# A change to a kernel

A Trainium2 kernel in Tile for eight cores. Each change is traced through the code before it is run; then its result is given, and at the end why.

## The inputs

From the reference program:

~~~python
D_MODEL = 1024
BATCH = 1
SEQ = 512
DEPTH = 1
HEAD_DIM = 64
NSA_HEADS = D_MODEL // (2 * HEAD_DIM)
NSA_KV_GROUPS = max(1, NSA_HEADS // 4)
NSA_HPG = NSA_HEADS // NSA_KV_GROUPS
NSA_CMP_LEN = 32
NSA_CMP_STRIDE = 16
NSA_CMP_HID = 128
NSA_SEL_BLOCK = 64
NSA_SEL_TOP = 16
NSA_WINDOW = 512
NSA_Q_CHUNK = 64
MOBA_HEADS = D_MODEL // (2 * HEAD_DIM)
MOBA_BLOCK = 256
MOBA_TOP = 3
MOBA_Q_CHUNK = 32
N_EXPERTS = 32
TOP_K = 4
D_FF = 1024
SWIGLU_LIMIT = 7.0
SWIGLU_ALPHA = 1.702
MOE_BLOCK = 128
EPS = 1e-6
NEG = -1e30
FORCE_SCORE = 1e4
NSA_W = NSA_HEADS * HEAD_DIM
NSA_KV_W = NSA_KV_GROUPS * HEAD_DIM
MOBA_W = MOBA_HEADS * HEAD_DIM
MIX_W = NSA_W + MOBA_W
IN_WIDTHS = (NSA_W, NSA_KV_W, NSA_KV_W, NSA_KV_W, NSA_KV_W, NSA_KV_W, NSA_KV_W,
             3 * NSA_HEADS, MOBA_W, MOBA_W, MOBA_W)
IN_W = sum(IN_WIDTHS)
kernel_name = 'hybrid_nsa_moba_moe_block'
_gather_blocks = jax.vmap(jax.vmap(lambda blocks, idx: blocks[idx]))
_drawn_inputs = setup_float32
def setup_float32(seed: int = 0) -> dict:
    key = jax.random.key(0)
    ks = jax.random.split(key, 21)
    n = jax.random.normal
    f32 = jnp.float32
    D = D_MODEL
    return {
        'x': n(ks[0], (BATCH, SEQ, D), f32),
        'c': n(ks[1], (BATCH, D), f32),
        'ada_w': n(ks[2], (DEPTH, D, 6 * D), f32) * (0.5 * D ** -0.5),
        'ada_b': n(ks[3], (DEPTH, 6 * D), f32) * 0.01,
        'ln1_g': 1.0 + 0.01 * n(ks[4], (DEPTH, D), f32),
        'ln2_g': 1.0 + 0.01 * n(ks[5], (DEPTH, D), f32),
        'w_in': n(ks[6], (DEPTH, D, IN_W), f32) * D ** -0.5,
        'nsa_q_gain': 1.0 + 0.01 * n(ks[7], (DEPTH, HEAD_DIM), f32),
        'nsa_k_gain': 1.0 + 0.01 * n(ks[8], (DEPTH, HEAD_DIM), f32),
        'nsa_cmp_pos': 0.1 * n(ks[9], (DEPTH, 2, NSA_CMP_LEN, HEAD_DIM), f32),
        'nsa_cmp_w1': n(ks[10], (DEPTH, 2, NSA_CMP_LEN * HEAD_DIM, NSA_CMP_HID), f32) * (NSA_CMP_LEN * HEAD_DIM) ** -0.5,
        'nsa_cmp_w2': n(ks[11], (DEPTH, 2, NSA_CMP_HID, HEAD_DIM), f32) * NSA_CMP_HID ** -0.5,
        'moba_q_gain': 1.0 + 0.01 * n(ks[12], (DEPTH, HEAD_DIM), f32),
        'moba_k_gain': 1.0 + 0.01 * n(ks[13], (DEPTH, HEAD_DIM), f32),
        'w_out': n(ks[14], (DEPTH, MIX_W, D), f32) * MIX_W ** -0.5,
        'router_w': n(ks[15], (DEPTH, D, N_EXPERTS), f32) * D ** -0.5,
        'router_b': 0.01 * n(ks[16], (DEPTH, N_EXPERTS), f32),
        'exp_w1': n(ks[17], (DEPTH, N_EXPERTS, D, 2 * D_FF), f32) * D ** -0.5,
        'exp_b1': 0.01 * n(ks[18], (DEPTH, N_EXPERTS, 2 * D_FF), f32),
        'exp_w2': n(ks[19], (DEPTH, N_EXPERTS, D_FF, D), f32) * D_FF ** -0.5,
        'exp_b2': 0.01 * n(ks[20], (DEPTH, N_EXPERTS, D), f32),
    }
def setup_float32(seed=0):
    import zlib
    import numpy as np
    out = dict(_drawn_inputs(seed))
    spreads = {}
    factors = {'ada_b': 3.58,
     'ln1_g': 8.0,
     'ln2_g': 4.694,
     'nsa_q_gain': 8.0,
     'nsa_k_gain': 8.0,
     'nsa_cmp_pos': 4.675,
     'moba_q_gain': 8.0,
     'moba_k_gain': 8.0,
     'router_b': 4.72,
     'exp_b1': 24.57,
     'exp_b2': 64.0}
    for name, (base, spread) in spreads.items():
        noise = np.random.default_rng([zlib.crc32(name.encode()), seed]).standard_normal(out[name].shape)
        drawn = base * np.exp(spread * noise) if base else spread * noise
        out[name] = jnp.asarray(drawn.astype(out[name].dtype))
    for name, factor in factors.items():
        out[name] = (out[name] * factor).astype(out[name].dtype)
    return out
def setup_inputs():
    return {k: jnp.asarray(v).astype(jnp.bfloat16) for k, v in setup_float32(0).items()}
~~~

## The kernel

This version passes the check below. Parts that the changes do not touch are left out, as marked.

~~~python
import numpy as np
import ml_dtypes
from contextlib import ExitStack
from concourse import bass, mybir
BF = mybir.dt.bfloat16
F32 = mybir.dt.float32
FH = mybir.dt.float16
I32 = mybir.dt.int32
ACT = mybir.ActivationFunctionType
ALU = mybir.AluOpType
AX = mybir.AxisListType
DEP = mybir.DependencyInfo(mybir.DependencyClass.Sync, mybir.DependencyReason.DATA)
GROUP = [list(range(8))]
ALL8 = ("core_a", "core_b", "hbm")
S, D, DFF, NE, EPC = 512, 1024, 1024, 32, 4
NEG = -30000.0
CAP = 128
C_ID, C_MQ, C_TRI, C_IOTA, C_CMQ, C_SEL16, C_SEL = 0, 128, 256, 384, 512, 636, 652
C_N = 908
KA = 3 * 512 + 31
WC = 579
def input_shard_spec():
    return {
        "exp_w1": (None, ALL8, None, None),
        "exp_b1": (None, ALL8, None),
        "exp_w2": (None, ALL8, None, None),
    }
def _consts():
    c = np.zeros((128, C_N), np.float32)
    p = np.arange(128)[:, None]
    f = np.arange(128)[None, :]
    c[:, C_ID:C_ID + 128] = p == f
    c[:, C_MQ:C_MQ + 128] = np.where(f <= p, 0, NEG)
# ... lines 34 to 36 left out
    for i in range(4):
        t = i * 128 + p
        c[:, C_CMQ + 31 * i:C_CMQ + 31 * i + 31] = np.where(16 * n[None, :] + 31 <= t, 0, NEG)
    c[:, C_SEL16:C_SEL16 + 16] = np.arange(16)[None, :] == p % 16
    m = np.arange(64)[None, :]
    for i in range(4):
        c[:, C_SEL + 64 * i:C_SEL + 64 * i + 64] = m == i * 16 + (p % 16)
# ... lines 44 to 62 left out
class Arena:
    def __init__(self, pool, start, size):
        self.pool, self.at, self.end = pool, start, start + size
    def tile(self, shape, dt, name):
        n = mybir.dt.size(dt)
        for s in shape[1:]:
            n *= s
        n = (n + 31) // 32 * 32
        assert self.at + n <= self.end, (name, self.at, n, self.end)
        t = self.pool.tile(shape, dt, name=name, offset=self.at)
        self.at += n
        return t
def kernel(tc, ins, outs):
    nc = tc.nc
    out = outs[0]
    cin = nc.inline_tensor(_consts(), name="kc_consts")
    qa_np, ka_np = _aug()
    qa_in = nc.inline_tensor(qa_np, name="kc_qaug")
    ka_in = nc.inline_tensor(ka_np, name="kc_kaug")
    pid = nc.sync.partition_id()
    pidg = nc.gpsimd.partition_id()
    KB = 1024
    E0 = 24 * KB
    W0 = 80 * KB
    NS = 6
    X0 = 176 * KB
    with ExitStack() as es:
        M = es.enter_context(tc.sbuf_pool(name="M", bufs=1))
        PS = es.enter_context(tc.psum_pool(name="PS", bufs=8))
        nb = [0]
        def bank(shape, dt=F32, name="bk"):
            nb[0] += 1
            return PS.tile(shape, dt, name=f"{name}{nb[0]}", tag="b")
        R0 = Arena(M, 0, E0)
        E = Arena(M, E0, W0 - E0)
        def slot_arena(i, n=1):
            return Arena(M, W0 + 16 * KB * i, 16 * KB * n)
        ident_t = R0.tile([128, 128], BF, "ident_t")
        C = R0.tile([128, C_N], BF, "C")
        ones = R0.tile([128, 128], BF, "ones")
        blk = R0.tile([128, 128], BF, "blk")
        identh = R0.tile([128, 128], FH, "identh")
        identf = R0.tile([128, 128], F32, "identf")
        epsn = {n: R0.tile([128, 1], F32, f"eps{n}") for n in (D, 64)}
        one1 = R0.tile([1, 1], FH, "one1")
        x2p = R0.tile([64, D], F32, "x2p")
        x2T = R0.tile([128, 8, 64], FH, "x2T")
        g2b = R0.tile([128, D], FH, "g2b")
        gown = R0.tile([64, NE + 1], FH, "gown")
        gn_ = R0.tile([64, NE], FH, "gn_")
        rg = R0.tile([128, 4], F32, "rg")
        GoT = R0.tile([NE, 64], FH, "GoT")
        b2s = R0.tile([NE, D], BF, "b2s")
        mod2 = R0.tile([128, 8, 4], FH, "mod2")
        m2r = R0.tile([32, 128], FH, "m2r")
        h2all = [R0.tile([128, 4, D // 2], FH, f"h2all{j}") for j in range(2)]
        gall = R0.tile([128, 4, NE + 1], FH, "gall")
        ge = R0.tile([128, 4, EPC], F32, "ge")
        mk = R0.tile([128, 4, EPC], BF, "mk")
        slot = R0.tile([128, 4, EPC], F32, "slot")
        cnti = R0.tile([1, EPC], I32, "cnti")
        ident = ident_t[:]
        EL = Arena(M, X0, 16 * KB)
        PR = EL.tile([128, 4, D], FH, "PR")
        ada1 = EL.tile([128, 8, 256], BF, "ada1")
        wo = EL.tile([128, D], BF, "wo")
        xown = EL.tile([64, D], BF, "xown")
        win = E.tile([128, 8, WC], BF, "win")
        hT = E.tile([128, 8, S], FH, "hT")
        xt = E.tile([128, 4, D], BF, "xt")
        cw1 = [E.tile([128, 8, 128], BF, f"cw1{c}") for c in range(2)]
        wog = E.tile([128, D], FH, "wog")
        c8 = E.tile([8, 128], BF, "c8")
        cw2 = E.tile([128, 2, 64], BF, "cw2")
        gn = E.tile([3, 128], BF, "gn")
        lng = E.tile([16, 128], BF, "lng")
        posr = E.tile([8, 128], BF, "posr")
        adab = E.tile([1, 768], BF, "adab")
        rw = E.tile([128, 8, NE], BF, "rw")
        rb = E.tile([1, NE], BF, "rb")
        b1r = R0.tile([128, 128], BF, "b1r")
        rwf = E.tile([128, 8, NE], F32, "rwf")
        qTT = E.tile([68, 2 * S], FH, "qTT")
        kTT = E.tile([68, KA], FH, "kTT")
        V = E.tile([128, 4, 195], FH, "V")
        one128 = E.tile([128, 1], F32, "one128")
        gates = E.tile([128, 4, 3], F32, "gates")
        pha = E.tile([128, 8, 64], FH, "pha")
        kcS = E.tile([128, S], FH, "kcS")
        cT = E.tile([128, 8], FH, "cT")
        cf = E.tile([128, 8], F32, "cf")
        ce = E.tile([128, 8], F32, "ce")
        mine1 = E.tile([128, 2], FH, "mine1")
        mine2 = E.tile([128, 4], FH, "mine2")
        mod1 = E.tile([128, 8, 2], FH, "mod1")
        ss = E.tile([128, 4], F32, "ss")
        rs = E.tile([128, 4], F32, "rs")
        lnT = E.tile([128, 16], F32, "lnT")
        gnT = E.tile([128, 3], F32, "gnT")
        posT = E.tile([128, 8], FH, "posT")
        aT = E.tile([128, 8], F32, "aT")
        bT = E.tile([128, 8], F32, "bT")
        A2T = E.tile([128, 8], F32, "A2T")
        cst = E.tile([64, NE], F32, "cst")
        sh2b = E.tile([64, D], FH, "sh2b")
        sh2T = E.tile([128, 8], F32, "sh2T")
        ea = E.at
        h, g = pid, pid // 4
        lh, dh = pid % 4 // 2, pid % 2
        lhg, dhg = pidg % 4 // 2, pidg % 2
        big = []
        def load(dst, src, depth=4, **kw):
            ins_ = nc.sync.dma_start(dst, src, **kw)
            if len(big) >= depth:
                tc.add_manual_dep(ins_.ins, big[-depth].ins.name, DEP, reason="shallow queue")
            big.append(ins_)
        nc.sync.dma_start(c8[:], ins["c"].rearrange("o (k p) -> (o k) p", p=128))
        nc.scalar.dma_start(ident_t[:], cin[:, C_ID:C_ID + 128])
        nc.scalar.dma_start(lng[0:8, :], ins["ln1_g"].rearrange("o (k p) -> (o k) p", p=128))
        nc.scalar.dma_start(lng[8:16, :], ins["ln2_g"].rearrange("o (k p) -> (o k) p", p=128))
        av = ins["ada_w"].rearrange("l (k p) c -> (l p) k c", p=128)
        for k in range(0, 8, 4):
            load(ada1[:, k:k + 4, :], av[:, k:k + 4, bass.ds(pid * 256, 256)])
        nc.gpsimd.dma_start(adab[:, 0:256], ins["ada_b"][:, bass.ds(pidg * 256, 256)])
        nc.gpsimd.dma_start(adab[:, 256:768], ins["ada_b"][:, bass.ds(pidg * 512 + 2048, 512)])
        xv = ins["x"].rearrange("b (i p) d -> (b p) i d", p=128)
        for i in range(4):
            load(xt[:, i, :], xv[:, i, :])
        load(C[:], cin[:, :])
        wv = ins["w_in"].rearrange("l (k p) c -> (l p) k c", p=128)
        cols = [(0, h * 64, 64), (64, h * 64 + 1304, 64), (256, g * 64 + dh * 32 + 512, 32), (288, g * 64 + dh * 32 + 640, 32),
                (320, h * 64 + 1816, 64), (128, g * 64 + 768, 64), (192, g * 64 + 1024, 64), (384, g * 64 + 896, 64), (448, g * 64 + 1152, 64),
                (512, h * 64 + 2328, 64), (576, h * 3 + 1280, 3)]
        def load_cw1():
            for c in range(2):
                cv_ = ins["nsa_cmp_w1"][0, c].rearrange("(h j q e d) n -> q h e d j n", h=2, j=8, q=2, e=2)
                for q in range(2):
                    r = 64 * q + 32 * c
                    load(cw1[c][r:r + 32, :, :], cv_[q, bass.ds(lh, 1), bass.ds(dh, 1)].rearrange("h e d j n -> (h e d) j n"))
        for n_, (dst, src, n) in enumerate(cols):
            if n_ == 5:
                load_cw1()
            load(win[:, :, dst:dst + n], wv[:, :, bass.ds(src, n)], allow_slow_non_contiguous=True)
        pieces = []
        def load_piece():
            n = len(pieces)
            e, part = divmod(n, 3)
            t = slot_arena(n % NS).tile([128, 8, 1024], BF, f"w{n}")
            w1 = ins["exp_w1"][0, e].rearrange("(k p) f -> p k f", p=128)
            w2 = ins["exp_w2"][0, e].rearrange("(k p) f -> p k f", p=128)
            src = (w1[:, :, 0:1024], w1[:, :, 1024:2048], w2)[part]
            if n == 11:
# ... lines 215 to 222 left out
        def late_loads():
            ada2 = late["ada2"] = Arena(M, E0 + 9280 + 8 * KB, 8 * KB).tile([128, 8, 512], BF, "ada2")
            for k in range(0, 8, 2):
                load(ada2[:, k:k + 2, :], av[:, k:k + 2, bass.ds(pid * 512 + 2048, 512)])
            wov = ins["w_out"].rearrange("l (s q p) c -> (l s) q p c", s=2, p=64)
            for s in range(2):
                load(wo[64 * s:64 * s + 64, :], wov[s, bass.ds(pid, 1)].rearrange("q p c -> (q p) c"))
            for _ in range(NS):
                load_piece()
        MAN = {mybir.EngineType.PE, mybir.EngineType.Activation, mybir.EngineType.DVE, mybir.EngineType.Pool}
# ... lines 233 to 247 left out
        for c in range(2):
            for q in range(2):
                r = 64 * q + 32 * (1 - c)
                nc.gpsimd.memset(cw1[c][r:r + 32, :, :], 0.0)
        nc.vector.memset(one128[:], 1.0)
        for r, c, nme in ((0, 0, "nsa_q_gain"), (0, 64, "moba_q_gain"), (1, 0, "nsa_k_gain"), (1, 64, "nsa_k_gain"),
                          (2, 0, "moba_k_gain"), (2, 64, "moba_k_gain")):
            nc.gpsimd.dma_start(gn[r:r + 1, c:c + 64], ins[nme][:, :])
        ea2 = ea + 2 * KB
        assert ea2 + 7 * KB <= W0, ea2
        wt = ones[:].unsqueeze(1).to_broadcast([128, 4, 128])
        pw = bank([128, S], name="pw")
        def warm(n):
            for _ in range(n):
                nc.tensor.matmul(pw[:].rearrange("p (a b) -> p a b", a=4), ones[:], wt, start=True, stop=True)
        def rsq(dst, src, n, p=128):
            nc.scalar.activation(dst, src, ACT.Ln, bias=epsn[n][0:p])
            nc.scalar.activation(dst, dst, ACT.Exp, scale=-0.5)
        warm(6)
        pt = bank([128, 8], BF)
        nc.tensor.transpose(pt[:], c8[:], ident[0:8, 0:8])
# ... lines 269 to 275 left out
        def mod_part(w, off, mine, mod, n, sem):
            pm = bank([128, n])
            for c in range(n):
                for k in range(8):
                    nc.tensor.matmul(pm[:, c:c + 1], w[:, k, 128 * c:128 * c + 128], cT[:, k:k + 1], start=k == 0, stop=False)
                nc.tensor.matmul(pm[:, c:c + 1], adab[0:1, off + 128 * c:off + 128 * c + 128], one1[:], start=False, stop=True)
            nc.vector.tensor_copy(mine[:], pm[:])
            return cc.remote_dma_broadcast_einops(mod[:], mine[:], remote_sem=sem, repeat="R p c -> S p R c")
        warm(2)
        inc_mod1 = mod_part(ada1, 0, mine1, mod1, 2, s_mod1)
        warm(6)
        for c in range(2):
            pv_ = ins["nsa_cmp_pos"][0, c].rearrange("(h j q) d -> q h j d", h=2, q=2)
            for q in range(2):
                r = 64 * q + 32 * c
                nc.gpsimd.dma_start(posr[:, r:r + 32], pv_[q, bass.ds(lhg, 1), :, bass.ds(dhg * 32, 32)].rearrange("h j d -> (h j) d"))
        cc.wait_inc(s_mod1, inc_mod1, acquire=[mod1[:]])
        junk = [hT[:, 2 * b:2 * b + 2, :].rearrange("p a s -> p (a s)") for b in range(2)]
# ... lines 294 to 302 left out
        rsq(rs[:], ss[:], D)
        warm(3)
        dx = [Arena(M, ea2 + KB * 5 + 256 * i, 256).tile([128, 128], FH, f"dx{i}") for i in range(4)]
        for i in range(4):
            nc.vector.tensor_scalar(dx[i][:], identh[:], rs[:, i:i + 1], 32.0, ALU.mult, ALU.mult)
        def ln1_chunk(k):
            ptx = bank([128, S], name="ptx")
            for i in range(4):
                nc.tensor.matmul(ptx[:, 128 * i:128 * i + 128], xt[:, i, 128 * k:128 * k + 128], dx[i][:], start=True, stop=True)
            if k % 2:
                nc.scalar.activation(hT[:, k, :], ptx[:], ACT.Identity, bias=bT[:, k:k + 1], scale=aT[:, k:k + 1])
            else:
                nc.vector.tensor_scalar(hT[:, k, :], ptx[:], aT[:, k:k + 1], bT[:, k:k + 1], ALU.mult, ALU.add)
        nc.gpsimd.dma_start(qTT[64:68, :], qa_in[bass.ds(pidg, 1), :, :].rearrange("o r t -> (o r) t"))
        nc.gpsimd.dma_start(kTT[64:68, :], ka_in[:, :])
        nc.gpsimd.dma_start(cw2[:], ins["nsa_cmp_w2"].rearrange("l c p d -> p (l c) d"))
        vp, ap = nc.vector.partition_id(), nc.scalar.partition_id()
        lv, la = vp % 4 // 2 * 16, ap % 4 // 2 * 16
        W = 495
        qT = [qTT[:, 512 * a:512 * a + 512] for a in range(2)]
        kT = [kTT[:, 512 * a:512 * a + 512] for a in range(3)]
        kTc = kTT[:, 1536:1567]
        class Normed:
            def __init__(self, n, cols, outs_, gi):
                self.outs, self.gi, self.rows, self.cols = outs_, gi, 64 * len(outs_), cols
                self.pz = bank([self.rows, S], name="pz")
                ar = Arena(M, ea2 + 3 * KB * (n % 2), 3 * KB)
                self.sq = ar.tile([self.rows, S], BF, f"sq{n}")
                self.rr = ar.tile([self.rows, S], F32, f"rr{n}")
            def mm(self, k0, k1):
                for k in range(k0, k1):
                    nc.tensor.matmul(self.pz[:], win[:, k, self.cols:self.cols + self.rows], hT[:, k, :], start=k == 0, stop=k == 7)
            def square(self):
                nc.scalar.activation(self.sq[:], self.pz[:], ACT.Square)
            def root(self):
                rows = self.rows
                pss = bank([rows, S], name="pss")
                nc.tensor.matmul(pss[:], blk[0:rows, 0:rows], self.sq[:], start=True, stop=True)
                rsq(self.rr[:], pss[:], 64, rows)
            def scale(self):
                for b, dst in enumerate(self.outs):
                    if dst is None:
                        continue
                    r = slice(64 * b, 64 * b + 64)
                    nc.vector.scalar_tensor_tensor(dst[0:64, :], self.pz[r, :], gnT[r, self.gi:self.gi + 1], self.rr[r, :], ALU.mult, ALU.mult)
        nA = Normed(0, 0, (qT[0], qT[1]), 0)
        for k in range(10):
            if k < 8:
                ln1_chunk(k)
            if k >= 2:
                nA.mm(k - 2, k - 1)
        late_loads()
        pt = bank([128, 3], BF)
        nc.tensor.transpose(pt[:], gn[:], ident[0:3, 0:3])
        pt2 = bank([128, 8], BF)
        nc.tensor.transpose(pt2[:], posr[:], ident[0:8, 0:8])
        nA.square()
        nc.vector.tensor_copy(gnT[:], pt[:])
        nc.vector.tensor_scalar_mul(gnT[:, 1:3], gnT[:, 1:3], 8.0)
        nc.vector.tensor_copy(posT[:], pt2[:])
        nc.vector.tensor_copy(identf[:], ident)
        nC = Normed(1, 256, (None, kT[2]), 2)
        nC.mm(0, 4)
        nA.root()
        nC.mm(4, 8)
        nA.scale()
        nC.square()
        nB = Normed(2, 128, (kT[0], kT[1]), 1)
        nB.mm(0, 3)
        nC.root()
        nB.mm(3, 8)
        pz = nC.pz
        nc.vector.tensor_copy(kcS[0:64, 0:W], pz[0:64, bass.ds(lv, W)])
        nC.scale()
        nc.scalar.copy(kcS[64:128, 0:W], pz[0:64, bass.ds(la + 1, W)])
        nB.square()
        def vproj(i):
            pB = bank([128, 195], name="pB")
            for k in range(8):
                nc.tensor.matmul(pB[:], hT[:, k, 128 * i:128 * i + 128], win[:, k, 384:579], start=k == 0, stop=k == 7)
            nc.scalar.copy(V[:, i, :], pB[:])
        vproj(0)
        ph = [bank([128, 32], name="ph") for _ in range(2)]
        for c in range(2):
            for j in range(8):
                nc.tensor.matmul(ph[c][:, 0:31], cw1[c][:, j, :], kcS[:, 2 * j:2 * j + 481:16], start=j == 0, stop=j == 7)
            for j in range(8):
                nc.tensor.matmul(ph[c][:, 31:32], cw1[c][:, j, :], posT[:, j:j + 1], start=j == 0, stop=j == 7)
        CA = Arena(M, ea2 + 6 * KB, W0 - ea2 - 6 * KB)
        phs = CA.tile([128, 64], FH, "phs")
        for c in range(2):
            nc.vector.tensor_copy(phs[:, 32 * c:32 * c + 32], ph[c][:])
        inc_pha = cc.remote_dma_broadcast_einops(pha[:], phs[:], remote_sem=s_pha, repeat="R p c -> S p R c")
        nc.gpsimd.dma_start(rw[:], ins["router_w"].rearrange("l (k p) e -> (l p) k e", p=128))
        nc.gpsimd.dma_start(rb[:], ins["router_b"][:, :])
        for i in range(4):
            nc.gpsimd.dma_start(xown[16 * i:16 * i + 16, :], ins["x"][0, bass.ds(pidg * 16 + 128 * i, 16), :])
        gf = gates[:]
        m2 = mod2[:].rearrange("p r c -> p (r c)")
        def spread(off, j):
            pb = bank([128, 512], name="pb")
            for k in range(4):
                r = off + 4 * j + k
                nc.tensor.matmul(pb[:, 128 * k:128 * k + 128], identh[0:32, r:r + 1].to_broadcast([32, 128]), m2r[:], start=True, stop=True)
            return slice(512 * j, 512 * j + 512), pb
        AT = Arena(M, ea, 2 * KB)
        oT = AT.tile([128, 4, 128], FH, "oT")
        st = AT.tile([128, 4, 16], F32, "st")
        sd = AT.tile([128, 4, 31], F32, "sd")
        PTR = [ea2 + 4 * KB, ea2 + 5 * KB, E0, E0 + KB]
        Pp = Arena(M, E0 + 9280, 8 * KB).tile([128, 4, D], FH, "Pp")
        vcA = CA.tile([31, 64], FH, "vcA")
        hx = R0.tile([128, 64], F32, "hx")
        gx = R0.tile([128, 2, 31], F32, "gx")
        gu = R0.tile([128, 2, 31], F32, "gu")
        hid = CA.tile([128, 2, 31], FH, "hid")
        kcq = R0.tile([31, 64], F32, "kcq")
        kss = CA.tile([31, 1], F32, "kss")
        kcn = CA.tile([31, 64], FH, "kcn")
        att = ((qT[1], kT[2], 2), (qT[0], kT[0], 0), (qT[0], kT[1], 1))
        items = [(3, 0), (2, 0), (1, 0), (0, 0), (3, 1), (3, 2), (2, 1), None, (2, 2), (1, 1), (1, 2), (0, 1), (0, 2)]
        N = len(items)
        Ps, PTs, pos_, pss_, pts_ = {}, {}, {}, {}, {}
        poT = bank([128, 4, 128], name="poT")
        begun = set()
        def stage_s(n):
            if items[n] is None:
                psc = pss_[n] = bank([128, 4, 31], name="psc")
                nc.tensor.matmul(psc[:].rearrange("p i n -> p (i n)"), ident, C[:, C_CMQ:C_CMQ + 124], start=True, stop=False, skip_group_check=True)
                for i in range(4):
                    nc.tensor.matmul(psc[:, i, :], qT[0][:, 128 * i:128 * i + 128], kTc, start=False, stop=i == 3, skip_group_check=True)
            else:
                i, a = items[n]
                q, k, _ = att[a]
                w = 128 * (i + 1)
                ps = pss_[n] = bank([128, w], name="ps")
                nc.tensor.matmul(ps[:], q[:, 128 * i:128 * i + 128], k[:, 0:w], start=True, stop=False, skip_group_check=True)
                nc.tensor.matmul(ps[:, w - 128:w], ident, C[:, C_MQ:C_MQ + 128], start=False, stop=True, skip_group_check=True)
        def stage_max(n):
            ps = pss_[n]
            if items[n] is None:
                nc.vector.tensor_reduce(st[:, :, 3], ps[:], AX.X, ALU.max)
                nc.vector.tensor_scalar_max(st[:, :, 3], st[:, :, 3], -20000.0)
                nc.vector.tensor_tensor(sd[:], ps[:], st[:, :, 3:4].to_broadcast([128, 4, 31]), ALU.subtract)
            else:
                i, a = items[n]
                nc.vector.tensor_reduce(st[:, i, a:a + 1], ps[:], AX.X, ALU.max, negate=True)
        def stage_exp(n):
            ar = Arena(M, ea2 + KB * (n % 4), KB)
            ps = pss_.pop(n)
            if items[n] is None:
                P = ar.tile([128, 4, 31], FH, f"P{n}")
                nc.scalar.activation(P[:], sd[:], ACT.Exp)
            else:
                i, a = items[n]
                P = ar.tile([128, 128 * (i + 1)], FH, f"P{n}")
                nc.scalar.activation(P[:], ps[:], ACT.Exp, bias=st[:, i, a:a + 1], accum_out=st[:, i, 4 + a:5 + a])
            Ps[n] = P
        def stage_rc(n):
            if items[n] is None:
                nc.vector.tensor_reduce(st[:, :, 7], Ps[n][:], AX.X, ALU.add)
                nc.vector.tensor_scalar_max(st[:, :, 7], st[:, :, 7], 1e-20)
                nc.vector.reciprocal(st[:, :, 11], st[:, :, 7])
                nc.vector.tensor_mul(st[:, :, 11], st[:, :, 11], gates[:, :, 0])
            else:
                i, a = items[n]
                nc.vector.reciprocal(st[:, i, 8 + a:9 + a], st[:, i, 4 + a:5 + a])
        def stage_norm(n):
            P = Ps[n]
            if items[n] is None:
                nc.vector.tensor_mul(P[:], P[:], st[:, :, 11:12].to_broadcast([128, 4, 31]))
            else:
                i, a = items[n]
                rc = st[:, i, 8 + a:9 + a]
                if a:
                    nc.vector.tensor_scalar(P[:], P[:], rc, gates[:, i, a:a + 1], ALU.mult, ALU.mult)
                else:
                    nc.vector.tensor_scalar_mul(P[:], P[:], rc)
        def stage_t(n):
            P = Ps.pop(n)
            rows, w = (31, 512) if items[n] is None else (128, 128 * (items[n][0] + 1))
            ptp = pts_[n] = bank([rows, w], FH, "ptp")
            for j in range(w // 128):
                src = P[:, j, :] if items[n] is None else P[:, 128 * j:128 * j + 128]
                nc.tensor.transpose(ptp[:, 128 * j:128 * j + 128], src, identh[:])
        def stage_copy(n):
            ptp = pts_.pop(n)
            PT = PTs[n] = Arena(M, PTR[n % 4], KB).tile(list(ptp.shape), FH, f"PT{n}")
            if n in DVE_COPY:
                nc.vector.tensor_copy(PT[:], ptp[:])
            else:
                nc.scalar.copy(PT[:], ptp[:])
        def first(rows):
            r = rows not in begun
            begun.add(rows)
            return r
        def stage_pv(n):
            PT = PTs.pop(n)
            if items[n] is None:
                nc.tensor.matmul(poT[0:64, :, :].rearrange("p i t -> p (i t)"), vcA[:], PT[:], start=first(0), stop=True, skip_group_check=True)
                return
            i, a = items[n]
            r = 0 if a else 64
            for j in range(i + 1):
                nc.tensor.matmul(poT[r:r + 64, i, :], V[:, j, 64 * att[a][2]:64 * att[a][2] + 64], PT[:, 128 * j:128 * j + 128], start=first(r), stop=j == i, skip_group_check=True)
        def fin_a(i):
            nc.vector.tensor_copy(oT[:, i, :], poT[:, i, :])
        def fin_b(i):
            for j in range(2):
                sl = slice(512 * j, 512 * j + 512)
                pp = bank([128, 512], name="pp")
                nc.tensor.matmul(pp[:], oT[:, i, :], wog[:, sl], start=True, stop=True)
                if j or i >= 2:
                    nc.scalar.copy(Pp[:, i, sl], pp[:])
                else:
                    nc.vector.tensor_copy(Pp[:, i, sl], pp[:])
            o_sent.append(cc.remote_dma_broadcast_einops(PR[:, i, :], Pp[:, i, :], remote_sem=s_pr, rearrange="R (S t) c -> S (R t) c"))
        def cmp0():
            cc.wait_inc(s_pha, inc_pha, acquire=[pha[:]])
            pg4 = pha[:, bass.ds(pidg // 4 * 4, 4), :]
            for d in range(3):
                nc.gpsimd.tensor_add(hx[:], pg4[:, d + 1, :], pg4[:, 0, :] if d == 0 else hx[:])
            for c in range(2):
                nc.gpsimd.tensor_scalar(gx[:, c, :], hx[:, 32 * c:32 * c + 31], hx[:, 32 * c + 31:32 * c + 32], None, ALU.add)
            nc.gpsimd.tensor_mul(gu[:], gx[:], gx[:])
            nc.gpsimd.tensor_scalar(gu[:], gu[:], 0.044715, 1.0, ALU.mult, ALU.add)
            nc.gpsimd.tensor_mul(gu[:], gu[:], gx[:])
            nc.gpsimd.tensor_scalar(gu[:], gu[:], -2.0 * 0.7978845608028654, 43.0, ALU.mult, ALU.min)
        def cmp1():
            nc.scalar.activation(gu[:], gu[:], ACT.Exp)
            nc.scalar.activation(gu[:], gu[:], ACT.Ln, bias=one128[:])
            nc.scalar.activation(gu[:], gu[:], ACT.Exp, scale=-1.0)
            nc.gpsimd.tensor_mul(hid[:], gu[:], gx[:])
        def cmp2():
            pk = pos_["pk"] = bank([31, 2, 64], name="pk")
            for c in range(2):
                nc.tensor.matmul(pk[:, c, :], hid[:, c, :], cw2[:, c, :], start=True, stop=True)
            nc.scalar.activation(kcq[:], pk[:, 0, :], ACT.Square, accum_out=kss[:])
            rsq(kss[:], kss[:], 64, 31)
            nc.vector.tensor_copy(vcA[:], pk[:, 1, :])
        def cmp3():
            pk = pos_["pk"]
            nc.vector.tensor_scalar_mul(kcn[:], pk[:, 0, :], kss[:])
        def cmp4():
            pkt = bank([64, 31], FH, "pkt")
            nc.tensor.transpose(pkt[:], kcn[:], identh[0:31, 0:31])
            nc.vector.tensor_scalar_mul(kTc[0:64, :], pkt[:], gnT[0:64, 1:2])
        def mod_a():
            cc.wait_inc(s_mod2, pos_["m2"], acquire=[mod2[:]])
            pm2 = bank([32, 128], FH, "pm2")
            nc.tensor.transpose(pm2[:], m2, identh[:])
            nc.vector.tensor_copy(m2r[:], pm2[:])
            nc.gpsimd.tensor_scalar(A2T[:], m2[:, 16:24], 1.0, 32.0, ALU.add, ALU.mult)
            nc.gpsimd.tensor_mul(A2T[:], A2T[:], lnT[:, 8:16])
            nc.gpsimd.tensor_copy(sh2T[:], m2[:, 8:16])
        def mod_b(j):
            sl, pb = spread(0, j)
            nc.vector.tensor_mul(wog[:, sl], pb[:], wo[:, sl])
        def mod_c():
            nc.gpsimd.tensor_copy(rwf[:], rw[:])
            nc.gpsimd.dma_start(b1r[0:64, :], ins["exp_b1"].rearrange("l e (c p) -> (l e c) p", p=128))
            nc.gpsimd.dma_start(b2s[:], ins["exp_b2"].rearrange("l e d -> (l e) d"))
        def mod_d(j):
            sl, pb = spread(8, j)
            (nc.vector.tensor_copy, nc.scalar.copy)[j](sh2b[:, sl], pb[0:64, :])
        def mod_e():
            pcs = bank([64, NE], name="pcs")
            for k in range(8):
                nc.tensor.matmul(pcs[:], sh2T[:, k:k + 1].to_broadcast([128, 64]), rwf[:, k, :], start=k == 0, stop=False)
            nc.tensor.matmul(pcs[:], ones[0:1, 0:64], rb[:], start=False, stop=True)
            nc.vector.tensor_copy(cst[:], pcs[:])
        def mod2_mm(half):
            w = late["ada2"]
            if not half:
                pos_["pm"] = bank([128, 4], name="pm")
            pm = pos_["pm"]
            for c in (2 * half, 2 * half + 1):
                for k in range(8):
                    nc.tensor.matmul(pm[:, c:c + 1], w[:, k, 128 * c:128 * c + 128], cT[:, k:k + 1], start=k == 0, stop=False)
                nc.tensor.matmul(pm[:, c:c + 1], adab[0:1, 256 + 128 * c:384 + 128 * c], one1[:], start=False, stop=True)
            if half:
                nc.vector.tensor_copy(mine2[:], pm[:])
                pos_["m2"] = cc.remote_dma_broadcast_einops(mod2[:], mine2[:], remote_sem=s_mod2, repeat="R p c -> S p R c")
        def gate_exp():
            nc.gpsimd.tensor_scalar(gf, V[:, :, 192:195], -1.0, 80.0, ALU.mult, ALU.min)
            nc.scalar.activation(gf, gf, ACT.Exp)
            nc.vector.tensor_scalar_add(gf, gf, 1.0)
            nc.vector.reciprocal(gf, gf)
        DVE_COPY = {9, 10, 11, 12}
        c_step = {items[n]: n + 5 for n in range(N)}
        extra = {0: [cmp0, lambda: vproj(1)], 1: [nB.root, lambda: vproj(2)], 2: [nB.scale, lambda: vproj(3)], 3: [cmp1, lambda: mod2_mm(0)],
                 4: [lambda: mod2_mm(1), gate_exp, cmp2], 5: [cmp3], 6: [cmp4], 9: [mod_a], 10: [lambda: mod_b(0), mod_c], 11: [lambda: mod_b(1)]}
        free = 0
        for i in (3, 2, 1, 0):
            s0 = max(free, c_step[(i, 2)], c_step[None])
            for d, f in enumerate((fin_a, fin_b)):
                extra.setdefault(s0 + d, []).append(lambda i=i, f=f: f(i))
            free = s0 + 1
        o_sent = []
        def at(f, n):
            if 0 <= n < N:
                f(n)
        for n in range(max(max(extra), N + 5) + 1):
            at(stage_s, n)
            at(stage_max, n - 1)
            at(stage_rc, n - 2)
            at(stage_t, n - 3)
            at(stage_copy, n - 4)
            at(stage_exp, n - 1)
            at(stage_norm, n - 2)
            at(stage_pv, n - 5)
            warm((0, 0, 1, 1, 1, 2, 2, 2, 1)[n] if n < 9 else 1)
            for f in extra.get(n, []):
                f()
        L = Arena(M, E0, 9280 + 8 * KB)
        x2a = L.tile([128, 8, 64], F32, "x2a")
        h2x = L.tile([64, D], FH, "h2x")
        sq2 = L.tile([128, 8, 64], BF, "sq2")
        x2h = L.tile([128, 8, 64], FH, "x2h")
        r2 = L.tile([64, 1], F32, "r2")
        lg = L.tile([64, NE], F32, "lg")
        m8 = L.tile([64, 8], F32, "m8")
        nm = L.tile([64, 1], F32, "nm")
        ex = L.tile([64, NE], F32, "ex")
        gs = L.tile([64, 1], F32, "gs")
        px2 = [bank([128, 4, 64], name="px2") for _ in range(2)]
        for k in range(8):
            nc.tensor.matmul(px2[k // 4][:, k % 4, :], xown[:, 128 * k:128 * k + 128], ident[0:64, 0:64], start=k % 4 == 0, stop=False, skip_group_check=True)
        mod_d(0)
        mod_d(1)
        mod_e()
        warm(10)
        cc.wait_inc(s_pr, sum(o_sent), acquire=[PR[:]])
        for i in (3, 2, 1, 0):
# ... lines 637 to 641 left out
        for b in (1, 0):
            nc.vector.tensor_mul(x2a[:, kh[b], :], px2[b][:], A2T[:, kh[b]].unsqueeze(2).to_broadcast([128, 4, 64]))
        warm(3)
        pss = bank([64, 1], name="pss2")
        for k in range(8):
            nc.tensor.matmul(pss[:], sq2[:, k, :], ones[:, 0:1], start=k == 0, stop=k == 7)
        rsq(r2[:], pss[:], D, 64)
        pl = bank([64, NE], name="pl")
        for n, k in enumerate((4, 5, 6, 7, 0, 1, 2, 3)):
            nc.tensor.matmul(pl[:], x2a[:, k, :], rwf[:, k, :], start=n == 0, stop=n == 7)
        nc.scalar.copy(x2h[:], x2a[:])
        warm(1)
        pts = []
        for j in range(2):
# ... lines 656 to 663 left out
        for b in range(2):
            nc.scalar.copy(x2T[:, kh[b], :], px2[b][:])
        def h2_half(j):
            nc.vector.scalar_tensor_tensor(h2x[:, 512 * j:512 * j + 512], pts[j][:].rearrange("p k n -> p (k n)"), r2[:],
                                           sh2b[:, 512 * j:512 * j + 512], ALU.mult, ALU.add)
# ... lines 669 to 677 left out
        for j in range(2):
            sl, pb = spread(24, j)
            nc.scalar.copy(g2b[:, sl], pb[:])
        px = bank([64, 8, 128], FH, name="pt3")
        for k in range(8):
            nc.tensor.transpose(px[:, k, :], x2T[:, k, :], identh[:])
        warm(3)
        cc.wait_inc(s_g, inc_g, acquire=[gall[:]])
        nc.scalar.preload_act_table_set("silu_and_others")
        E = Arena(M, E0, W0 - E0)
        XT = E.tile([128, EPC, 8, 128], BF, "XT")
        YT = E.tile([128, 8, 128], FH, "YT")
        GT = E.tile([128, EPC, 4, 128], FH, "GT")
        Y = E.tile([128, EPC, D], FH, "Y")
        us = [E.tile([128, 2, 8, 128], F32, f"u{b}") for b in range(2)]
        sg = E.tile([128, 8, 128], F32, "sg")
        hhs = [E.tile([128, 8, 128], BF, f"hh{b}") for b in range(2)]
        sel = E.tile([128, EPC, 4, 128], BF, "sel")
        selg = E.tile([128, 4, 128], FH, "selg")
        own = gall[:, :, bass.ds(vp * 4, 4)]
        nc.vector.tensor_scalar(mk[:], own, 0.0, None, ALU.is_gt)
        pp = bank([128, 5, EPC], name="rank")
        for i in (4, 0, 1, 2, 3):
# ... lines 701 to 707 left out
        def shapes(e):
            for eng in (nc.tensor, nc.vector):
                n = eng.value_load(cnti[0:1, e:e + 1], min_val=1, max_val=CAP)
                r0, r1 = eng.shape_register(2 * e), eng.shape_register(2 * e + 1)
                if eng is nc.tensor:
                    eng.move_shape([r0, r1], [[(1, n)], [(0, n)]])
                    sh_pe[e], sh_bc[e] = r0, r1
                else:
                    eng.move_shape([r0], [[(1, n), (128, 4)]])
                    sh_ve[e] = r0
        def make_sel(e):
            for i in range(4):
                nc.vector.tensor_scalar(sel[:, e, i, :], C[:, C_IOTA:C_IOTA + 128], slot[:, i, e:e + 1], None, ALU.is_equal)
        def gather(e):
            for q in range(2):
                if e == 0:
                    cc.wait_inc(s_h2[q], inc_h2[q], acquire=[h2all[q][:]])
                px = bank([128, 4, 128], name="pxd")
                for kk in range(4):
                    k = 4 * q + kk
                    for i in range(4):
                        nc.tensor.matmul(px[:, kk, :].shape_from_register(sh_pe[e]), h2all[q][:, i, 128 * kk:128 * kk + 128],
                                         sel[:, e, i, :].shape_from_register(sh_pe[e]), start=i == 0, stop=i == 3)
                nc.vector.tensor_copy(XT[:, e, 4 * q:4 * q + 4, :].shape_from_register(sh_ve[e]), px[:].shape_from_register(sh_ve[e]))
        def make_gt(e):
            for i in range(4):
                nc.gpsimd.tensor_scalar(selg[:, i, :], sel[:, e, i, :], ge[:, i, e:e + 1], None, ALU.mult)
            pg = bank([128, 512], FH, "pg")
            for i in range(4):
                nc.tensor.transpose(pg[:, 128 * i:128 * i + 128], selg[:, i, :], identh[:])
            nc.scalar.copy(GT[:, e, :, :].rearrange("p i t -> p (i t)"), pg[:])
        def up(e, s):
            u, hh, w = us[e % 2], hhs[e % 2], pieces[3 * e + s]
            for m4 in range(2):
                mr = slice(4 * m4, 4 * m4 + 4)
                pu = bank([128, 4, 128], name="pu")
                for mm in range(4):
# ... lines 745 to 749 left out
                    nc.tensor.matmul(o, b1r[:], C[:, C_ID + c:C_ID + c + 128].shape_from_register(sh_bc[e]), start=False, stop=True)
                src, dst = pu[:].shape_from_register(sh_ve[e]), u[:, s, mr, :].shape_from_register(sh_ve[e])
                if s == 0:
                    nc.vector.tensor_scalar(dst, src, 7.0, None, ALU.min)
                    nc.scalar.activation(sg[:, mr, :], u[:, 0, mr, :], ACT.Silu, scale=1.702)
                else:
                    nc.vector.tensor_scalar(dst, src, 7.0, -7.0, ALU.min, ALU.max)
                    nc.vector.scalar_tensor_tensor(hh[:, mr, :], u[:, 1, mr, :], 1.0, sg[:, mr, :], ALU.add, ALU.mult)
            return hh
        def down(e, hh, sl):
            n = sl.stop - sl.start
            py = bank([128, n], name="py")
            for k in range(8):
                nc.tensor.matmul(py[:], hh[:, k, :], pieces[3 * e + 2][:, k, sl], start=k == 0, stop=k == 7)
            nc.vector.tensor_mul(Y[:, e, sl], py[:], g2b[:, sl])
        def down_t(e, hh):
            w = pieces[3 * e + 2]
            for m4 in range(2):
                py = bank([128, 4, 128], name="pyt")
                for mm in range(4):
                    m = 4 * m4 + mm
                    for k in range(8):
                        nc.tensor.matmul(py[:, mm, :].shape_from_register(sh_pe[e]), w[:, k, 128 * m:128 * m + 128],
                                         hh[:, k, :].shape_from_register(sh_pe[e]), start=k == 0, stop=k == 7)
                nc.vector.tensor_copy(YT[:, 4 * m4:4 * m4 + 4, :].shape_from_register(sh_ve[e]), py[:].shape_from_register(sh_ve[e]))
        def turn(e):
            pt = bank([128, D], FH, name="pty")
            for m in range(8):
                nc.tensor.transpose(pt[:, 128 * m:128 * m + 128], YT[:, m, :], identh[:])
            for j in range(2):
                sl = slice(512 * j, 512 * j + 512)
                nc.vector.tensor_mul(Y[:, e, sl], pt[:, sl], g2b[:, sl])
        def pre_combine():
            TA = slot_arena(0, 2)
            Pacc = TA.tile([128, 4, D], FH, "Pacc")
            for j in range(2):
                sl = slice(512 * j, 512 * j + 512)
                for i in range(4):
                    pf = bank([128, 512], name="pf")
                    for f in range(3):
                        nc.tensor.matmul(pf[:], GT[:, f, i, :], Y[:, f, sl], start=f == 0, stop=f == 2)
                    nc.scalar.copy(Pacc[:, i, sl], pf[:])
            return TA, Pacc
        make_sel(0)
        shapes(0)
        pob = []
        pgo = bank([NE, 64], FH, name="pgo")
        nc.tensor.transpose(pgo[:], gn_[:], identh[0:64, 0:64])
        nc.vector.tensor_copy(GoT[:], pgo[:])
        for j in range(2):
            po = bank([64, 512], name="pob")
            nc.tensor.matmul(po[:], GoT[:], b2s[:, 512 * j:512 * j + 512], start=True, stop=True)
            pob.append(po)
        warm(2)
        for b in range(2):
            nc.gpsimd.memset(us[b][:], 0.0)
        nc.gpsimd.memset(sg[:], 0.0)
        nc.gpsimd.memset(YT[:], 0.0)
        gather(0)
        for j in range(2):
            sl = slice(512 * j, 512 * j + 512)
            nc.vector.tensor_mul(x2p[:, sl], pob[j][:], g2b[0:64, sl])
            nc.vector.tensor_add(x2p[:, sl], x2p[:, sl], px[:, 4 * j:4 * j + 4, :].rearrange("p k n -> p (k n)"))
        col.close()
        XA = Arena(M, X0, 16 * KB)
        NQ, CW = 4, 256
        PR2 = [XA.tile([128, 4, CW], FH, f"PR2{j}") for j in range(NQ)]
        allo = [XA.tile([128, 4, CW], BF, f"allo{j}") for j in range(NQ)]
        cc = col.enter_context(tc.collective(replica_groups=GROUP, shared_outs=[t[:] for t in PR2 + allo], sems=2 * NQ))
        nc.vector.reciprocal(rg[:], gall[:, :, NE])
        nc.vector.tensor_scalar_mul(rg[:], rg[:], 1.0 / 1.702)
# ... lines 821 to 838 left out
        P2 = [TA.tile([128, 4, CW], FH, f"P2{j}") for j in range(NQ)]
        fin = [TA.tile([64, CW], BF, f"fin{j}") for j in range(NQ)]
# ... lines 841 to 843 left out
        def down_chunk(j):
            sl = slice(CW * j, CW * j + CW)
            pf[j] = [bank([128, 2, CW], name="pfl") for _ in range(2)]
            for i in (2, 3):
                nc.tensor.matmul(pf[j][1][:, i % 2, :], identh[:], Pacc[:, i, sl], start=i == 2, stop=False, skip_group_check=True)
            down(3, hh, sl)
        def partial(j):
            sl = slice(CW * j, CW * j + CW)
            for i in range(4):
                nc.tensor.matmul(pf[j][i // 2][:, i % 2, :], GT[:, 3, i, :], Y[:, 3, sl], start=i == 0, stop=True, skip_group_check=True)
            nc.vector.tensor_add(P2[j][:, 0:2, :], pf[j][0][:], Pacc[:, 0:2, sl])
            nc.scalar.copy(P2[j][:, 2:4, :], pf[j][1][:])
            incs[j] = cc.remote_dma_broadcast_einops(PR2[j][:], P2[j][:], remote_sem=cc.sems[2 * j], rearrange="R (S t) i c -> S (R t) i c")
        def reduce_chunk(j):
            sl = slice(CW * j, CW * j + CW)
            cc.wait_inc(cc.sems[2 * j], incs[j], acquire=[PR2[j][:]])
            po = bank([64, CW], name="pored")
            for i in range(4):
                nc.tensor.matmul(po[:], C[:, C_SEL + 64 * i:C_SEL + 64 * i + 64], PR2[j][:, i, :], start=i == 0, stop=i == 3)
            nc.vector.tensor_add(fin[j][:], po[:], x2p[:, sl])
            incs[4 + j] = cc.remote_dma_broadcast_einops(allo[j][:], fin[j][:], remote_sem=cc.sems[2 * j + 1], repeat="R (i t) c -> S (R t) i c", sizes={"i": 4})
        def store(j):
            cc.wait_inc(cc.sems[2 * j + 1], incs[4 + j], acquire=[allo[j][:]])
            nc.sync.dma_start(ov[:, :, CW * j:CW * j + CW], allo[j][:])
# ... lines 868 to 873 left out
~~~

## The check

Each version is built for the chip and then run in the instruction-level simulator with its race detector on. The run must end, and the outputs must be finite and agree with the reference within bounds. A version can fail by a data race, a semaphore race, a deadlock, NaN or inf, wrong values, a read of memory that it has not written, or a refusal by the build. The simulator fills memory that was never written with NaN and refuses most reads of bytes that still belong to an earlier tile. Tile gives a tile its slot at its first write; tiles of one tag take their slots in the order in which the code first writes them, while other ready work may be reordered; a deadlock over slots is found when the kernel is built. The race detector takes semaphore waits and drains, with what follows from them, as order. Queue order serves between TensorE's matmuls and transposes, except in the row-tile case below; on another engine it does not order a compute instruction's write after an earlier compute instruction's read, whatever the distance. It also counts as data races, when nothing orders them, two engines on one PSUM bank and 32-partition quadrant, reads included; two matmuls from different row tiles of one tiling mode into one bank and quadrant; and two Pool instructions in which different Q7 cores both read or both write the same 16 partitions, the cores being counted from each operand's start partition. A wait on an engine's compute instruction covers its earlier compute instructions. Most reads of SBUF or PSUM bytes last written under another tensor's name are refused, padding included.

## Change 1, to the kernel above

~~~diff
--- before.py
+++ after.py
@@ -339,10 +339,9 @@
                 pss = bank([rows, S], name="pss")
                 nc.tensor.matmul(pss[:], blk[0:rows, 0:rows], self.sq[:], start=True, stop=True)
                 rsq(self.rr[:], pss[:], 64, rows)
-            def scale(self):
-                for b, dst in enumerate(self.outs):
-                    if dst is None:
-                        continue
+            def scale(self, *bs):
+                for b in bs:
+                    dst = self.outs[b]
                     r = slice(64 * b, 64 * b + 64)
                     nc.vector.scalar_tensor_tensor(dst[0:64, :], self.pz[r, :], gnT[r, self.gi:self.gi + 1], self.rr[r, :], ALU.mult, ALU.mult)
         nA = Normed(0, 0, (qT[0], qT[1]), 0)
@@ -365,7 +364,7 @@
         nC.mm(0, 4)
         nA.root()
         nC.mm(4, 8)
-        nA.scale()
+        nA.scale(1)
         nC.square()
         nB = Normed(2, 128, (kT[0], kT[1]), 1)
         nB.mm(0, 3)
@@ -373,8 +372,8 @@
         nB.mm(3, 8)
         pz = nC.pz
         nc.vector.tensor_copy(kcS[0:64, 0:W], pz[0:64, bass.ds(lv, W)])
-        nC.scale()
-        nc.scalar.copy(kcS[64:128, 0:W], pz[0:64, bass.ds(la + 1, W)])
+        nc.vector.tensor_copy(kcS[64:128, 0:W], pz[0:64, bass.ds(lv + 1, W)])
+        nC.scale(1)
         nB.square()
         def vproj(i):
             pB = bank([128, 195], name="pB")
@@ -393,10 +392,7 @@
         for c in range(2):
             nc.vector.tensor_copy(phs[:, 32 * c:32 * c + 32], ph[c][:])
         inc_pha = cc.remote_dma_broadcast_einops(pha[:], phs[:], remote_sem=s_pha, repeat="R p c -> S p R c")
-        nc.gpsimd.dma_start(rw[:], ins["router_w"].rearrange("l (k p) e -> (l p) k e", p=128))
-        nc.gpsimd.dma_start(rb[:], ins["router_b"][:, :])
-        for i in range(4):
-            nc.gpsimd.dma_start(xown[16 * i:16 * i + 16, :], ins["x"][0, bass.ds(pidg * 16 + 128 * i, 16), :])
+        nB.root()
         gf = gates[:]
         m2 = mod2[:].rearrange("p r c -> p (r c)")
         def spread(off, j):
@@ -420,7 +416,7 @@
         kss = CA.tile([31, 1], F32, "kss")
         kcn = CA.tile([31, 64], FH, "kcn")
         att = ((qT[1], kT[2], 2), (qT[0], kT[0], 0), (qT[0], kT[1], 1))
-        items = [(3, 0), (2, 0), (1, 0), (0, 0), (3, 1), (3, 2), (2, 1), None, (2, 2), (1, 1), (1, 2), (0, 1), (0, 2)]
+        items = [(3, 0), (2, 0), (1, 0), (0, 0), (3, 1), (3, 2), (2, 1), (2, 2), None, (1, 1), (1, 2), (0, 1), (0, 2)]
         N = len(items)
         Ps, PTs, pos_, pss_, pts_ = {}, {}, {}, {}, {}
         poT = bank([128, 4, 128], name="poT")
@@ -528,6 +524,8 @@
             nc.gpsimd.tensor_scalar(gu[:], gu[:], 0.044715, 1.0, ALU.mult, ALU.add)
             nc.gpsimd.tensor_mul(gu[:], gu[:], gx[:])
             nc.gpsimd.tensor_scalar(gu[:], gu[:], -2.0 * 0.7978845608028654, 43.0, ALU.mult, ALU.min)
+            nc.gpsimd.dma_start(rw[:], ins["router_w"].rearrange("l (k p) e -> (l p) k e", p=128))
+            nc.gpsimd.dma_start(rb[:], ins["router_b"][:, :])
         def cmp1():
             nc.scalar.activation(gu[:], gu[:], ACT.Exp)
             nc.scalar.activation(gu[:], gu[:], ACT.Ln, bias=one128[:])
@@ -560,6 +558,8 @@
             nc.vector.tensor_mul(wog[:, sl], pb[:], wo[:, sl])
         def mod_c():
             nc.gpsimd.tensor_copy(rwf[:], rw[:])
+            for i in range(4):
+                nc.gpsimd.dma_start(xown[16 * i:16 * i + 16, :], ins["x"][0, bass.ds(pidg * 16 + 128 * i, 16), :])
             nc.gpsimd.dma_start(b1r[0:64, :], ins["exp_b1"].rearrange("l e (c p) -> (l e c) p", p=128))
             nc.gpsimd.dma_start(b2s[:], ins["exp_b2"].rearrange("l e d -> (l e) d"))
         def mod_d(j):
@@ -590,8 +590,9 @@
             nc.vector.reciprocal(gf, gf)
         DVE_COPY = {9, 10, 11, 12}
         c_step = {items[n]: n + 5 for n in range(N)}
-        extra = {0: [cmp0, lambda: vproj(1)], 1: [nB.root, lambda: vproj(2)], 2: [nB.scale, lambda: vproj(3)], 3: [cmp1, lambda: mod2_mm(0)],
-                 4: [lambda: mod2_mm(1), gate_exp, cmp2], 5: [cmp3], 6: [cmp4], 9: [mod_a], 10: [lambda: mod_b(0), mod_c], 11: [lambda: mod_b(1)]}
+        extra = {0: [cmp0, lambda: vproj(1)], 1: [lambda: nA.scale(0), lambda: vproj(2)], 2: [lambda: nB.scale(0), lambda: vproj(3)],
+                 3: [lambda: nB.scale(1), cmp1, lambda: mod2_mm(0)],
+                 4: [lambda: mod2_mm(1), gate_exp], 5: [cmp2], 6: [cmp3], 7: [cmp4], 9: [mod_a], 10: [lambda: mod_b(0), mod_c], 11: [lambda: mod_b(1)]}
         free = 0
         for i in (3, 2, 1, 0):
             s0 = max(free, c_step[(i, 2)], c_step[None])
@@ -800,7 +801,6 @@
             po = bank([64, 512], name="pob")
             nc.tensor.matmul(po[:], GoT[:], b2s[:, 512 * j:512 * j + 512], start=True, stop=True)
             pob.append(po)
-        warm(2)
         for b in range(2):
             nc.gpsimd.memset(us[b][:], 0.0)
         nc.gpsimd.memset(sg[:], 0.0)
~~~

### Trace

1. The hunks in order.
   - `Normed.scale(*bs)` scales only the named halves, and the `None` skip goes.
   - `nA.scale(1)` stays in place, so the qT[0] half is deferred.
   - The second kcS copy moves from ScalarE to VectorE with offset `lv + 1`, and `nC.scale(1)` follows it.
   - The rw, rb and xown loads leave their old place, and `nB.root()` goes there.
   - In `items`, `None` moves from index 7 to 8 and (2,2) takes 7.
   - `cmp0` gains the rw and rb loads; `mod_c` gains the xown loads.
   - `extra` gets nA.scale(0) at 1, nB.scale(0) at 2, nB.scale(1) at 3, cmp2/3/4 at 5/6/7.
   - `warm(2)` before the memsets goes.

2. Halves of `scale`. nA has outs (qT[0], qT[1]): calls 1 and 0, both covered. nC has (None, kT[2]): only 1, so `dst` is never None. nB has (kT[0], kT[1]): calls 0 and 1. The operands stay one PSUM tensor, one SBUF tensor and a pointer scalar, with gnT and rr on the same start partition. Nothing new for VectorE there.

3. The kcS copy. `lv` is 0 or 16, so `lv + 1 + 495` is at most 512, the width of pz. Input is PSUM rows 0:64, output SBUF rows 64:128. Is that shift legal on VectorE? The unchanged `scalar_tensor_tensor(dst[0:64, :], self.pz[r, :], ...)` with r = 64:128 already shifts by 64 the other way. Later reads `kcS[:, 2 * j:2 * j + 481:16]` end at column 14 + 480 = 494, the last column written. Both halves are written before the ph matmuls.

4. Readers of deferred results. Items 0 to 3 use qT[1] and kT[2], both written before the loop. Item 4, (3,1), reads qT[0] and kT[0] at step 4; these are written at the ends of steps 1 and 2. Item 5, (3,2), reads kT[1] at step 5; it is written at the end of step 3. Every write precedes its read in the code.

5. Shared bytes. `Arena(M, ea2 + 3 * KB * (n % 2), 3 * KB)` puts nA (n=0) and nB (n=2) at the same place: sq at ea2, 1024 bytes; rr at ea2+1024, 2048 bytes. `nB.root()` now comes before the loop and writes nB.rr, while nA.scale(0), in step 1, still reads nA.rr. Does that read hit another tile's data? nB.rr takes the bytes at its first write and must await the release of nA.rr, which depends on all nA.rr accessors, the later-coded one included. The original has this form: P0 at ea2 is written by `stage_exp` in step 1, before `nB.root` of that step reads nB.sq on the same bytes. So the question turns into one about order, not stale bytes.

6. Can that wait be met? nB's Ln on ScalarE waits for nA.scale(0) on VectorE. That needs nA.pz, gnT and nA.rr, all earlier. Ahead of it on VectorE in the loop stands stage_max(0), which needs only ps0 from TensorE, over qT[1] and kT[2]. No path returns to nB's Ln. This one is met even in code order.

7. P tiles over nB. P0 at ea2 awaits nB.sq, read by the pss matmul before the loop. P1 at ea2+1024 (768 bytes) and P2 at ea2+2048 (512 bytes) both lie on nB.rr, whose last reader is nB.scale(1) in step 3. exp(1) is coded in step 2. In step 3 the VectorE order in the code is stage_max(2), stage_rc(1), then nB.scale(1). stage_rc(1) reads the accumulator output of exp(1), which awaits nB.rr, which awaits nB.scale(1). In strict code order on VectorE this would be a cycle.

8. Is code order binding? stage_rc(1) is not ready until exp(1) has been placed. nB.scale(1) reads nB.pz, gnT and nB.rr and writes kT[1]; none depends on st, P1 or exp(1). It is ready work, and Tile may put it before stage_rc(1). P1 has its own bytes to wait for, and no new tile is first written by nB.scale(1). The dependency graph itself is acyclic: nA.scale(0), nB Ln/Exp, nB.scale(0) and (1), exp(1), rc(1). It rests on reordering within one queue, so it remains the main risk.

9. PSUM banks, eight. Deferred holders are pw, nA.pz until scale(0), nB.pz until scale(1), and nB's pss until Ln. poT takes its bank only at step 5, with stage_pv(0). Around step 3 the code holds pw, nB.pz, ps1, ps2, ps3, ptp0 and a vproj bank: seven. nA.pz, nC.pz, ph and nB's pss have releases that ask for no later bank. exp(1) awaits nB.scale(1), which allocates nothing. No circular hold follows.

10. The compressed branch. hid is made in cmp1 at step 3, pk in cmp2 at 5, kcn in cmp3 at 6, kTc in cmp4 at the end of 7. stage_s(8) for `None` runs at step 8. vcA comes at 5 and is read by stage_pv(8) at step 13. gate_exp at 4 follows vproj(3) at 2, and the first gates use is stage_norm(4) at 6.

11. poT accumulation. Rows 0:64 begin with (3,1) at step 9, `start=True`. `None` comes at step 13 with start False, after (2,2) at 12; columns of i=1 and i=0 have clear bits, so it overwrites, and (1,1) then adds. The Trainium skill says a flagless matmul adds where the bit is set and overwrites where it is clear. Order of the sums does not matter.

12. Output steps. c_step is 10 for (3,2), 12 for (2,2), 13 for None, 15 for (1,2), 17 for (0,2). fin_a falls at 13, 14, 15, 17 and fin_b one later, so the last step is 18 = N + 5. mod_b at 10 and 11 precedes the first fin_b at 14. P8 and PT8 use index 0: 248 bytes in a 1 KiB slot, and 1024 bytes in PTR[0].

13. Moved loads. rw and rb are issued in cmp0 at step 0 and first read in mod_c at 10 and mod_e after the loop. xown is issued at step 10 and first read by the px2 matmuls after the loop; four loads of 16 rows cover 64. `wait_inc(s_pha, inc_pha)` depends on broadcasts already coded, none on rw. That closes without a missing writer.

14. `warm(2)` only wrote pw, which no printed line reads, and carried no wait. Its removal just frees TensorE time.

15. Weighing: no stale read, race or wrong index was found. The riskiest access is exp(1) writing P1 over nB.rr before nB.scale(1) in the code; it closes because nB.scale(1) needs nothing from P1 and is ready for VectorE first. If the reordering did not happen, a build deadlock would be met first. The forecast is a pass.

Verdict before the run: it passes the check (chance of passing: 75 in 100).

### Result

The version deadlocked.

~~~text
concourse.bass_interp.DeadlockException: Deadlock detected!
Tile P1_583 (needed by I-584, InstActivation from kernel.py::455) is waiting for a slot of tag 'offset=75456 bytes=768 bufs=1 align_bytes=32' of pool 'M' (bufs=1); live tiles on the bytes of that tag's free slots: rr2_454.
Tile ps34_636 (needed by I-637, InstMatmult from kernel.py::435) is waiting for a slot of tag 'b' of pool 'PS' (bufs=8); all of that tag's slots are held by pB30_588, pm33_617, ps27_561, ps29_578, ps31_598, ptp32_603, pw1_227, pz18_452.
Tile w6_1528 (needed by I-1529, InstDMACopy from kernel.py::175) is waiting for a slot of tag 'offset=81920 bytes=16384 bufs=1 align_bytes=32' of pool 'M' (bufs=1); all of that tag's slots are held by w0_372.
If the tiles on a line above must be live at the same time, raise bufs= for their tag or give some of them another tag.
If tiles on the same bytes must be live at the same time, give one of them other bytes, for example with offset= or a larger ring window.
Core 0, ins I-597, InstTensorCopy from kernel.py::382 deadlocked waiting for instruction I-584, InstActivation from kernel.py::455 to start in instruction I-597
Core 0, ins I-602, InstReciprocal from kernel.py::465 deadlocked waiting for instruction I-584, InstActivation from kernel.py::455 to complete in instruction I-602
Core 0, ins I-609, InstActivation from kernel.py::455 deadlocked waiting for instruction I-597, InstTensorCopy from kernel.py::382 to start in instruction I-609
Core 0, ins I-610, InstTensorScalarPtr from kernel.py::476 deadlocked waiting for instruction I-602, InstReciprocal from kernel.py::465 to complete in instruction I-610
Core 0, ins I-610, InstTensorScalarPtr from kernel.py::476 deadlocked waiting for instruction I-584, InstActivation from kernel.py::455 to complete in instruction I-610
Core 0, ins I-612, InstTensorScalarPtr from kernel.py::346 deadlocked waiting for instruction I-610, InstTensorScalarPtr from kernel.py::476 to start in instruction I-612
[cut]
~~~

## Trying a fix

Step 7 of the trace found this cycle and step 8 dismissed it. P1_583, needed by I-584 at line 455, waits for rr2_454; I-602 and I-610 wait for I-584, and I-612 at line 346 is queued behind I-610. The repair must code `nB.scale(1)` before `stage_rc(1)`: step 2 is enough.

~~~diff
--- before.py
+++ after.py
@@ -591,6 +591,6 @@
         DVE_COPY = {9, 10, 11, 12}
         c_step = {items[n]: n + 5 for n in range(N)}
-        extra = {0: [cmp0, lambda: vproj(1)], 1: [lambda: nA.scale(0), lambda: vproj(2)], 2: [lambda: nB.scale(0), lambda: vproj(3)],
-                 3: [lambda: nB.scale(1), cmp1, lambda: mod2_mm(0)],
+        extra = {0: [cmp0, lambda: vproj(1)], 1: [lambda: nA.scale(0), lambda: vproj(2)], 2: [lambda: nB.scale(0, 1), lambda: vproj(3)],
+                 3: [cmp1, lambda: mod2_mm(0)],
                  4: [lambda: mod2_mm(1), gate_exp], 5: [cmp2], 6: [cmp3], 7: [cmp4], 9: [mod_a], 10: [lambda: mod_b(0), mod_c], 11: [lambda: mod_b(1)]}
         free = 0
~~~

Both readers of nB's `rr` now stand on VectorE after `stage_norm(0)` and before `stage_rc(1)`. Neither needs `exp(1)`, so `rr2` is released, P1 gets its bytes, and the ScalarE copies and PSUM banks behind it free up. No tile is added. What remains is a later fault hidden by the deadlock: a bank shortage around `cmp2` to `cmp4`, or the moved `None` item and loads. Counts of banks and steps there look sound, so a pass is likely. Chance of passing: 84 in 100.

The patched version passed the check.

The run confirms that coding both halves of `nB.scale` in step 2 removes the deadlock, and that no fault that the check finds stood behind it; the patched version was not run on a chip. The patch cures the fault and gives up only the later place of `nB.scale(1)`; the other deferrals stay. The cause's "must code" is too strong: by the code, giving nB's `rr` or `P1` other bytes would break this circle as well.

## Why change 1 failed

The deciding rule: `tc.manual_schedule` fixes VectorE's order in this kernel, so, as the message shows, a later instruction on VectorE stays queued behind an earlier one that waits, although nothing in its data ties it to that one. Where an engine's order is fixed in this way, a reader on it that has to release a tile's bytes therefore needs a place ahead of whatever waits there for their next writer, unless the circle is broken in another way, for example by giving that writer or the tile itself other bytes. Before the change the addresses were the same, but all of `nB.scale` was coded in step 2, ahead of `stage_rc(1)` in step 3.

On a chip. The build stops while the instructions are being ordered, so no program exists and nothing reaches a chip.

The trace in hindsight. Step 7's VectorE order leaves out `stage_norm(1)`, which stands directly ahead of `nB.scale(1)` among the waiting instructions. Step 8 rested on a permission: "It is ready work, and Tile may put it before stage_rc(1)." It named this as the main risk and still let the circle go. Comparing with the kernel before the change would have shown that no overtaking had been needed there.

Step 8's "The dependency graph itself is acyclic" leaves out the VectorE order that closes the cycle. Step 15 repeats the error: `nB.scale(1)` is not "ready for VectorE first", because it stands behind `stage_rc(1)` and `stage_norm(1)` there.

Step 9 counted seven PSUM banks around step 3 and missed `pm` from `mod2_mm(0)`, which lasts until `mod2_mm(1)`; the message lists eight held. The full pool is not the root cause: nB's `pz` was waiting for the same `nB.scale(1)`, and the patched version passes with no bank added or taken away.

To carry over. When a change defers the last reader of a tile whose bytes a later tile reuses, check whether that reader now stands, on its own engine, behind an instruction that waits, directly or through others, for the first writer of the reusing tile. If it does, and `tc.manual_schedule` fixes the order on that engine as it does here, do not count on reordering to break the circle.
